# A change to a kernel

A Trainium2 kernel in Tile. Each change is traced through the code before it is run; then its result is given, and at the end why.

## The inputs

From the reference program:

~~~python
D_MODEL = 1024
BATCH = 1
SEQ = 2048
DEPTH = 1
HEAD_DIM = 64
D_MIX = D_MODEL
RG_WIDTH = 3 * D_MIX // 8
HG_WIDTH = 3 * D_MIX // 8
SC_WIDTH = D_MIX - RG_WIDTH - HG_WIDTH
RG_HEADS = RG_WIDTH // HEAD_DIM
HG_HEADS = HG_WIDTH // HEAD_DIM
RG_CONV = 4
SC_CONV = 3
FFN_CONV = 3
RG_C = 8.0
HG_CHUNK = 64
D_FF = 2816
PLE_DIM = 256
EPS = 1e-6
PROJ_SIZES = [RG_WIDTH, RG_WIDTH,
              HG_WIDTH, HG_WIDTH, HG_WIDTH, HG_WIDTH,
              SC_WIDTH, SC_WIDTH, SC_WIDTH]
N_PROJ = sum(PROJ_SIZES)
PROJ_SPLITS = [int(s) for s in np.cumsum(PROJ_SIZES)[:-1]]
kernel_name = 'hymba_style_rglru_hgrn2_shortconv_hybrid'
_drawn_inputs = setup_inputs
def setup_inputs(seed: int = 0) -> dict:
    key = jax.random.key(seed)
    ks = jax.random.split(key, 24)
    n = jax.random.normal
    f32 = jnp.float32
    u = jax.random.uniform(ks[10], (DEPTH, RG_WIDTH), f32, 0.9, 0.999)
    a0 = u ** (1.0 / RG_C)
    rg_lambda = jnp.log(a0) - jnp.log1p(-a0)
    return {
        'x': n(ks[0], (BATCH, SEQ, D_MODEL), f32),
        'p': n(ks[1], (DEPTH, BATCH, SEQ, PLE_DIM), f32),
        'norm_mix_gain': 1.0 + 0.02 * n(ks[2], (DEPTH, D_MODEL), f32),
        'w_in': n(ks[3], (DEPTH, D_MODEL, N_PROJ), f32) * D_MODEL ** -0.5,
        'rg_conv_w': n(ks[4], (DEPTH, RG_CONV, RG_WIDTH), f32) * RG_CONV ** -0.5,
        'rg_conv_b': 0.01 * n(ks[5], (DEPTH, RG_WIDTH), f32),
        'rg_w_r': n(ks[6], (DEPTH, RG_HEADS, HEAD_DIM, HEAD_DIM), f32) * HEAD_DIM ** -0.5,
        'rg_b_r': 0.01 * n(ks[7], (DEPTH, RG_HEADS, HEAD_DIM), f32),
        'rg_w_i': n(ks[8], (DEPTH, RG_HEADS, HEAD_DIM, HEAD_DIM), f32) * HEAD_DIM ** -0.5,
        'rg_b_i': 0.01 * n(ks[9], (DEPTH, RG_HEADS, HEAD_DIM), f32),
        'rg_lambda': rg_lambda,
        'hg_lower_bounds': 0.1 * n(ks[11], (DEPTH, HG_WIDTH), f32),
        'sc_conv_w': n(ks[12], (DEPTH, SC_CONV, SC_WIDTH), f32) * SC_CONV ** -0.5,
        'mix_out_gain': 1.0 + 0.02 * n(ks[13], (DEPTH, D_MIX), f32),
        'w_out': n(ks[14], (DEPTH, D_MIX, D_MODEL), f32) * D_MIX ** -0.5,
        'norm_ffn_gain': 1.0 + 0.02 * n(ks[15], (DEPTH, D_MODEL), f32),
        'ffn_w_up': n(ks[16], (DEPTH, D_MODEL, 2 * D_FF), f32) * D_MODEL ** -0.5,
        'ffn_conv_w': n(ks[17], (DEPTH, FFN_CONV, 2 * D_FF), f32) * FFN_CONV ** -0.5,
        'ffn_w_down': n(ks[18], (DEPTH, D_FF, D_MODEL), f32) * D_FF ** -0.5,
        'ple_w_proj': n(ks[19], (DEPTH, PLE_DIM, D_MODEL), f32) * PLE_DIM ** -0.5,
        'ple_w_gate': n(ks[20], (DEPTH, D_MODEL, D_MODEL), f32) * D_MODEL ** -0.5,
        'final_norm_gain': 1.0 + 0.02 * n(ks[21], (D_MODEL,), f32),
    }
def setup_inputs(seed=0):
    import zlib
    import numpy as np
    out = dict(_drawn_inputs(seed))
    spreads = {}
    factors = {'rg_b_r': 23.712,
     'rg_b_i': 8.0,
     'mix_out_gain': 4.031,
     'norm_ffn_gain': 5.063,
     'final_norm_gain': 7.536}
    for name, (base, spread) in spreads.items():
        noise = np.random.default_rng([zlib.crc32(name.encode()), seed]).standard_normal(out[name].shape)
        drawn = base * np.exp(spread * noise) if base else spread * noise
        out[name] = __import__('jax').numpy.asarray(drawn.astype(out[name].dtype))
    for name, factor in factors.items():
        out[name] = (out[name] * factor).astype(out[name].dtype)
    return out
~~~

## The kernel

This version passes the check below.

~~~python
from contextlib import ExitStack
import numpy as np
import concourse.bass as bass
import concourse.tile as tile
from concourse import mybir
from concourse._compat import with_exitstack
F32 = mybir.dt.float32
F32R = mybir.dt.float32r
I32 = mybir.dt.int32
AF = mybir.ActivationFunctionType
ALU = mybir.AluOpType
AX = mybir.AxisListType
P = 128
SEQ = 2048
NH = 2
TH = SEQ // NH
CH = 512
NC = TH // CH
D = 1024
KD = D // P
DFF = 2816
NJ = DFF // P
PLE = 256
NP = PLE // P
EPS = 1e-6
C = 64
NL = 6
JG = 4
VCOLS = [("g1", 8), ("g2", 8), ("g3", 8), ("gm", 8), ("rcw", 12), ("rcb", 3), ("rbr", 3), ("rbi", 3),
         ("lam", 3), ("hlb", 3), ("scw", 6), ("fcw", 132)]
VOFF = {}
NV = 0
for _n, _w in VCOLS:
    VOFF[_n] = NV
    NV += _w
KIDENT, KONES, KBLK = 0, 128, 256
NK = 384
@with_exitstack
def trunk(ctx, tc, xT, pT, w_in, w_out, w_up, w_down, w_pp, w_pg, wr_bd, wi_bd, vecs, consts, masks, out):
    nc = tc.nc
    cp = ctx.enter_context(tc.tile_pool(name="cp", bufs=1))
    wp = ctx.enter_context(tc.tile_pool(name="wp", bufs=3))
    bp = ctx.enter_context(tc.tile_pool(name="bp", bufs=34))
    sp = ctx.enter_context(tc.tile_pool(name="sp", bufs=4))
    mm = ctx.enter_context(tc.tile_pool(name="mm", bufs=2, space=bass.MemoryType.PSUM))
    sm = ctx.enter_context(tc.tile_pool(name="sm", bufs=4, space=bass.MemoryType.PSUM))
    ACT = nc.scalar.activation
    TT = nc.vector.tensor_tensor
    TS = nc.vector.tensor_scalar
    STT = nc.vector.scalar_tensor_tensor
    MUL, ADD, SUB = ALU.mult, ALU.add, ALU.subtract
    MM = nc.tensor.matmul
    uid = [0]
    last_act = [None]
    def nm(s):
        uid[0] += 1
        return f"{s}_{uid[0]}"
    def t4(name="t4", dt=F32):
        return bp.tile([P, TH], dt, tag="b", name=nm(name))
    def split_chunk(src, name, eng=None):
        t = t4(name, F32R)
        split(t[:, :CH], t[:, CH:], src, eng)
        return t
    def t2(name="t2"):
        return sp.tile([P, CH], F32, tag="t2", name=nm(name))
    def ps2(name="ps2"):
        return mm.tile([P, TH], F32, tag="mm", name=nm(name))
    def ps1(n=CH, name="ps1"):
        return sm.tile([P, n], F32, tag="sm", name=nm(name))
    def cks(c):
        return slice(c * CH, (c + 1) * CH)
    wlist = []
    def ffn_order():
        ev = []
        groups = [list(range(j0, min(j0 + JG, NJ))) for j0 in range(0, NJ, JG)]
        for gi, js in enumerate(groups):
            for i, j in enumerate(js):
                ev.append(("up", j, None))
                if gi > 0 and i == (0 if gi < len(groups) - 1 else len(js) - 1):
                    ev.append(("down", gi - 1, groups[gi - 1]))
        ev.append(("down", len(groups) - 1, groups[-1]))
        return ev
    def kc(w):
        return w.rearrange("p k c -> p (k c)")
    IN_UNITS = [9, 6, 12, 15, 10, 7, 13, 16, 11, 8, 14, 17, 0, 3, 1, 4, 2, 5, 20, 22, 18, 21, 23, 19]
    for _ in range(NH):
        wlist += [kc(w_in[m]) for m in IN_UNITS]
        wlist += [kc(w_out[m]) for _ in range(NC) for m in range(KD)]
        for ev, i, js in ffn_order():
            if ev == "up":
                wlist += [kc(w_up[i]), kc(w_up[NJ + i])]
            else:
                per = KD // len(js)
                for m0 in range(0, KD, per):
                    wlist.append(w_down[m0 : m0 + per, :, js[0] : js[-1] + 1, :].rearrange("m p j c -> p m (j c)"))
        wlist += [kc(w_pg[m]) for _ in range(NC) for m in range(KD)]
    wq = []
    wpos = [0]
    def w_issue():
        if wpos[0] >= len(wlist):
            return
        src = wlist[wpos[0]]
        wpos[0] += 1
        w = wp.tile([P, 2, D], F32R, tag="w", name=nm("w"))
        raw = wp.tile([P, D], F32, tag="wr", name=nm("wr"), bufs=2)
        dst = raw
        if len(src.shape) == 3:
            dst = dst.rearrange("p (a b) -> p a b", b=src.shape[2])
        nc.sync.dma_start(dst, src)
        split(w[:, 0, :], w[:, 1, :], raw)
        wq.append(w)
    def w_next(ahead=2):
        while len(wq) <= ahead and wpos[0] < len(wlist):
            w_issue()
        return wq.pop(0)
    def split(hi, lo, src, eng=None):
        last_act[0] = ACT(hi, src, AF.Copy)
        (eng or nc.vector).tensor_tensor(lo, src, hi.bitcast(F32), op=SUB)
    def wsl(w, k):
        return w[:, 0, k * P : (k + 1) * P], w[:, 1, k * P : (k + 1) * P]
    def mm3(ps, wk, rk, start, stop):
        MM(ps, wk[0], rk[0], start=start, stop=False)
        MM(ps, wk[0], rk[1], start=False, stop=False)
        MM(ps, wk[1], rk[0], start=False, stop=stop)
    def hsl(t):
        return t[:, :CH], t[:, CH:]
    def proj_gen(ps, w, hs, order=None, k0=0, k1=KD):
        order = order or list(range(KD))
        for i in range(k0, k1):
            k = order[i]
            mm3(ps, wsl(w, k), hsl(hs[k]), i == 0, i == len(order) - 1)
            yield
    def run(g):
        for _ in g:
            pass
    kt = cp.tile([P, NK], F32, name="kt")
    ident = kt[:, KIDENT : KIDENT + P]
    onecol = kt[:, KONES : KONES + 1]
    blk = kt[:, KBLK : KBLK + P]
    vt = cp.tile([P, NV], F32, name="vt")
    def vec(name, i):
        o = VOFF[name] + i
        return vt[:, o : o + 1]
    epsc = cp.tile([P, 1], F32, name="epsc")
    class Norm:
        def __init__(self):
            self.sqs = []
        def add(self, src, last=False, big=False):
            sq = t4("sq")[:, :CH] if big else t2("sq")
            ACT(sq, src, AF.Square)
            if self.sqs and not last:
                TT(self.sqs[0], self.sqs[0], sq, op=ADD)
            else:
                self.sqs.append(sq)
        def rstd(self):
            pm = ps1(4, "pm")
            n = len(self.sqs)
            for t in range(4):
                for i, sq in enumerate(self.sqs):
                    MM(pm[:, t : t + 1], sq[:, t * P : (t + 1) * P], onecol, start=i == 0, stop=i == n - 1)
            v = sp.tile([P, 16], F32, tag="tiny", name=nm("v"), bufs=4)
            m, r, s, u = (v[:, 4 * i : 4 * i + 4] for i in range(4))
            TS(m, pm, 1.0 / D, EPS, op0=MUL, op1=ADD)
            ACT(s, m, AF.Sqrt)
            nc.vector.reciprocal(r, s)
            TT(u, r, r, op=MUL)
            TT(u, u, m, op=MUL)
            TS(u, u, -0.5, 1.5, op0=MUL, op1=ADD)
            TT(r, r, u, op=MUL)
            self.r = r
        def bcast(self):
            pr = ps1(name="pr")
            for t in range(4):
                MM(pr[:, t * P : (t + 1) * P], self.r[:, t : t + 1].to_broadcast([P, P]), ident, start=True, stop=True)
            return pr
    def head_norm(y, gain, scale=1.0):
        sq = t4("sqh")
        ACT(sq, y, AF.Square, scale=scale)
        yield
        for c in range(NC):
            pm = ps1(name="pmh")
            MM(pm, blk, sq[:, cks(c)], start=True, stop=True)
            ACT(sq[:, cks(c)], pm, AF.Ln, bias=epsc)
        ACT(sq, sq, AF.Exp, scale=-0.5)
        STT(y, y, gain, sq, op0=MUL, op1=MUL)
    ms = cp.tile([P, 64], F32, name="ms")
    nc.vector.memset(ms, 0.0)
    lam = vt[:, VOFF["lam"] : VOFF["lam"] + 3]
    c_neg, c_y, c_s, c_s2, c_p, nc8, pc8 = (ms[:, 3 * i : 3 * i + 3] for i in range(7))
    lbw, lbs, hlb, hom = (ms[:, 24 + 3 * i : 27 + 3 * i] for i in range(4))
    g8 = ms[:, 40:43]
    def derived():
        TS(c_neg, lam, -1.0, None, op0=MUL)
        TT(c_y, lam, c_neg, op=ALU.min)
        ACT(c_y, c_y, AF.Exp)
        hl = vt[:, VOFF["hlb"] : VOFF["hlb"] + 3]
        TT(lbw, hl, hl, op=SUB)
        ACT(lbw, lbw, AF.Exp)
        nc.vector.reciprocal(lbs, lbw)
        TT(lbw, lbw, lbs, op=MUL)
        TT(hlb, lbw, lbw, op=SUB)
        TS(hom, hlb, -1.0, 1.0, op0=MUL, op1=ADD)
        TS(c_s, c_y, 2.0, None, op0=ADD)
        nc.vector.reciprocal(c_s2, c_s)
        TT(c_s, c_y, c_s2, op=MUL)
        TT(c_s2, c_s, c_s, op=MUL)
        nc.vector.memset(c_p, 1.0 / 17)
        for i in (15, 13, 11, 9, 7, 5, 3, 1):
            TT(c_p, c_p, c_s2, op=MUL)
            TS(c_p, c_p, 1.0 / i, None, op0=ADD)
        TT(c_p, c_p, c_s, op=MUL)
        TS(c_neg, c_neg, 0.0, None, op0=ALU.max)
        STT(c_p, c_p, 2.0, c_neg, op0=MUL, op1=ADD)
        TS(pc8, c_p, 8.0, None, op0=MUL)
        TS(nc8, c_p, -8.0, None, op0=MUL)
        TS(g8, vt[:, VOFF["gm"] + 3 : VOFF["gm"] + 6], 0.125, None, op0=MUL)
    rgw = cp.tile([P, 2, 3, P], F32, name="rgw")
    mk = cp.tile([P, NL, C], I32, name="mk")
    utail = cp.tile([P, 3, 3], F32, name="utail")
    ctail = cp.tile([P, 2, 2], F32, name="ctail")
    ftail = cp.tile([P, 2 * NJ, 2], F32, name="ftail")
    hcar = cp.tile([P, 3], F32, name="hcar")
    scar = cp.tile([P, 3, C], F32, name="scar")
    def conv(dst, src, taps, bias, tail, first, last):
        n = len(taps)
        if bias is None:
            ACT(dst, src, AF.Copy, scale=taps[0])
        else:
            ACT(dst, src, AF.Identity, scale=taps[0], bias=bias)
        for d in range(1, n):
            STT(dst[:, d:TH], src[:, 0 : TH - d], taps[d], dst[:, d:TH], op0=MUL, op1=ADD)
            if not first:
                STT(dst[:, 0:d], tail[:, n - 1 - d : n - 1], taps[d], dst[:, 0:d], op0=MUL, op1=ADD)
        if not last:
            nc.vector.tensor_copy(tail, src[:, TH - n + 1 : TH])
    def h_apply(dst, xs, gain, pr, pool=()):
        for k in range(KD):
            s = t2("hx")
            STT(s, xs[k], vec(gain, k), pr, op0=MUL, op1=MUL)
            dst[k] = split_chunk(s, "h", nc.gpsimd if k in pool else None)
            yield
    def stats_stream(hf, c):
        n = Norm()
        for k in range(KD):
            s = t2("xs")
            nc.gpsimd.dma_start(s, xT[k, :, hf * TH + c * CH : hf * TH + (c + 1) * CH])
            n.add(s)
        n.rstd()
        return n
    def stats_stream(hf, c):
        n = Norm()
        for k in range(KD):
            s = t2("xs")
            nc.gpsimd.dma_start(s, xT[k, :, hf * TH + c * CH : hf * TH + (c + 1) * CH])
            n.add(s)
        n.rstd()
        return n
    nc.vector.memset(epsc, EPS)
    warm = cp.tile([P, 1], F32, name="warm")
    ACT(warm, epsc, AF.Sqrt)
    h = [[None] * KD for _ in range(NC)]
    x0 = [[], []]
    def x0_load(c):
        for k in range(0, KD, 2):
            t = t4("x0")
            nc.sync.dma_start(t.rearrange("p (k t) -> p k t", k=2), xT[k : k + 2, :, cks(c)].rearrange("k p t -> p k t"))
            x0[c] += [t[:, :CH], t[:, CH:]]
    x0_load(0)
    nc.sync.dma_start(kt, consts)
    w_issue()
    nc.sync.dma_start(vt, vecs)
    x0_load(1)
    w_issue()
    norms = [Norm(), Norm()]
    for k in range(KD):
        norms[0].add(x0[0][k])
    norms[0].rstd()
    for i, _ in enumerate(h_apply(h[0], x0[0], "g1", norms[0].bcast(), (1, 3, 5, 7))):
        norms[1].add(x0[1][i])
    norms[1].rstd()
    for i, _ in enumerate(h_apply(h[1], x0[1], "g1", norms[1].bcast(), (1, 3, 5, 7))):
        pass
    with tc.issue_after(last_act[0].ins):
        derived()
    nc.scalar.dma_start(mk, masks)
    nc.scalar.dma_start(rgw[:, 0], wr_bd)
    nc.scalar.dma_start(rgw[:, 1], wi_bd)
    nc.vector.memset(hcar, 0.0)
    nc.vector.memset(scar, 0.0)
    for hf in range(NH):
        first, last = hf == 0, hf == NH - 1
        T0 = hf * TH
        mx = tc.alloc_tile_pool(name=f"mx{hf}", bufs=1)
        accs, qzs = [], []
        for i in range(NC):
            t = mx.tile([P, 8, P], F32, name=nm("acc"))
            nc.gpsimd.memset(t, 0.0)
            accs.append(t)
        for i in range(2):
            t = mx.tile([P, 8, 2, C], F32, name=nm("qz"))
            nc.gpsimd.memset(t, 0.0)
            qzs.append(t)
        y = [None] * KD
        z = {}
        def hg_f(j, ps):
            f, K = t4("f"), t4("K")
            ACT(f, ps, AF.Sigmoid)
            TS(f, f, hom[:, j : j + 1], hlb[:, j : j + 1], op0=MUL, op1=ADD)
            TS(K, f, -1.0, 1.0, op0=MUL, op1=ADD)
            T = t4("T")
            tl = [f]
            o = 0
            for l in range(NL):
                n = TH >> (l + 1)
                src = tl[-1].rearrange("p (n two) -> p n two", two=2)
                dst = T[:, o : o + n]
                TT(dst, src[:, :, 0], src[:, :, 1], op=MUL)
                tl.append(dst)
                o += n
            z["K", j], z["T", j] = K, tl
        def hg_q(j, ps):
            Q, dv = t4("Q"), t4("dv")
            ACT(Q, ps, AF.Silu)
            TT(dv, Q, z["K", j], op=MUL)
            TT(Q, Q, z["T", j][0], op=MUL)
            z["Q", j], z["dv", j] = Q, dv
        def hg_v(j, ps):
            v = t4("v")
            ACT(v, ps, AF.Copy)
            z["v", j] = v
        def hg_g(j, ps):
            sg = t4("sg")
            ACT(sg, ps, AF.Silu)
            z["sg", j] = sg
        def rg_u(j, ps):
            u = t4("u")
            conv(u, ps, [vec("rcw", j * 4 + 3 - d) for d in range(4)], vec("rcb", j), utail[:, j, :], first, last)
            z["u", j] = u
        def rg_g(j, ps):
            g = t4("ge")
            ACT(g, ps, AF.Gelu_apprx_tanh)
            z["ge", j] = g
        def sc_c(j, ps):
            cc = t4("cc")
            ACT(cc, ps, AF.Copy)
            z["cc", j] = cc
        def sc_v(j, ps):
            cc, yt = z["cc", j], t4("ysc")
            TT(cc, cc, ps, op=MUL)
            conv(yt, cc, [vec("scw", j * 3 + 2 - d) for d in range(3)], None, ctail[:, j, :], first, last)
            z["y", j] = yt
        def sc_b(j, ps):
            TT(z["y", j], z["y", j], ps, op=MUL)
        EVAC = [(9, hg_f), (6, hg_q), (12, hg_v), (15, hg_g), (0, rg_u), (3, rg_g), (20, sc_c), (22, sc_v), (18, sc_b)]
        def evac(m, ps):
            for b0, fn in EVAC:
                if b0 <= m < b0 + (3 if b0 < 18 else 2):
                    fn(m - b0, ps)
        done = [0]
        def gemm():
            ws, pss = [w_next(), w_next()], [ps2("pz"), ps2("pz")]
            for c in range(NC):
                for i in range(2):
                    yield from proj_gen(pss[i][:, cks(c)], ws[i], h[c])
                    if c == NC - 1:
                        evac(IN_UNITS[i], pss[i])
                        done[0] += 1
            for m in IN_UNITS[2:]:
                w, ps = w_next(), ps2("pz")
                for c in range(NC):
                    yield from proj_gen(ps[:, cks(c)], w, h[c])
                evac(m, ps)
                done[0] += 1
        G = gemm()
        def fill(n):
            for _ in range(n):
                if next(G, 1) == 1:
                    return
        def fill_to(units):
            while done[0] < units and next(G, 1) is None:
                pass
        def weave(chain, units, steps):
            quanta = (units - done[0]) * NC * KD
            i = 0
            for _ in chain:
                i += 1
                fill(max(0, round(quanta * i / steps) - round(quanta * (i - 1) / steps)))
            fill_to(units)
        def hg_chain(j):
            K, Q, dv, v, tl = (z[n, j] for n in ("K", "Q", "dv", "v", "T"))
            for c in range(NC):
                pd = ps1(name="pd")
                MM(pd, blk, dv[:, cks(c)], start=True, stop=True)
                STT(dv[:, cks(c)], v[:, cks(c)], 64.0, pd, op0=MUL, op1=MUL)
            for l in range(NL):
                hb = 1 << l
                n = TH // (2 * hb)
                qz = qzs[l % 2]
                Kv = K.rearrange("p (n two h) -> p n two h", two=2, h=hb)
                Qv = Q.rearrange("p (n two h) -> p n two h", two=2, h=hb)
                Tv = tl[l].rearrange("p (n two) -> p n two", two=2)
                for hd in range(2):
                    rows = slice(hd * C, (hd + 1) * C)
                    ACT(qz[rows, :, hd, :].rearrange("p a (n h) -> p a n h", h=hb),
                        Q[rows, :].rearrange("p (a n two h) -> p a n two h", a=8, two=2, h=hb)[:, :, :, 1, :], AF.Copy)
                TT(Qv[:, :, 1, :], Qv[:, :, 1, :], Tv[:, :, 0:1].to_broadcast([P, n, hb]), op=MUL)
                yield
                pls = []
                for c in range(NC):
                    pl = ps1(name="pl")
                    for t in range(4):
                        tk = c * CH + t * P
                        MM(pl[:, t * P : (t + 1) * P], K[:, tk : tk + P], qz[:, c * 4 + t].rearrange("p a b -> p (a b)"),
                           start=True, stop=True)
                    pls.append(pl)
                TT(Kv[:, :, 0, :], Kv[:, :, 0, :], Tv[:, :, 1:2].to_broadcast([P, n, hb]), op=MUL)
                for c in range(NC):
                    av = accs[c].rearrange("p a (n two h) -> p a n two h", two=2, h=hb)[:, :, :, 1, :]
                    mv = mk[:, l, :].rearrange("p (n h) -> p n h", h=hb)[:, None, :, :].to_broadcast([P, 8, C // hb, hb])
                    nc.vector.copy_predicated(av, mv, pls[c].rearrange("p (a n h) -> p a n h", a=8, h=hb))
            yield
            prevS = scar[:, j, :]
            for c in range(NC):
                vT, kT = t2("vT"), t2("kT")
                for src, dst in ((v, vT), (K, kT)):
                    pt = ps1(name="pt")
                    for t in range(4):
                        tk = c * CH + t * P
                        nc.tensor.transpose(pt[:, t * P : (t + 1) * P], src[:, tk : tk + P], ident)
                    ACT(dst, pt, AF.Copy)
                yield
                pu = [ps1(4 * C, "pu"), ps1(4 * C, "pu")]
                for n in range(8):
                    t, rows = n // 2, slice((n % 2) * C, (n % 2) * C + C)
                    for hd in range(2):
                        cols = slice(t * P + hd * C, t * P + (hd + 1) * C)
                        MM(pu[n % 2][hd * C : (hd + 1) * C, t * C : (t + 1) * C], kT[rows, cols], vT[rows, cols],
                           start=True, stop=True)
                S = mx.tile([P, 8, C], F32, tag="S", name=nm("S"), bufs=2)
                Sin = []
                for n in range(8):
                    Sin.append(prevS)
                    STT(S[:, n, :], prevS, tl[NL][:, c * 8 + n : c * 8 + n + 1],
                        pu[n % 2][:, (n // 2) * C : (n // 2 + 1) * C], op0=MUL, op1=ADD)
                    prevS = S[:, n, :]
                pi = ps1(name="pi")
                for t in range(4):
                    for hd in range(2):
                        MM(pi[hd * C : (hd + 1) * C, t * P : (t + 1) * P], vT[:, t * P + hd * C : t * P + (hd + 1) * C],
                           accs[c][:, t * 2 + hd, :], start=True, stop=True)
                TT(dv[:, cks(c)], dv[:, cks(c)], pi, op=ADD)
                yield
                po = ps1(name="po")
                for n in range(8):
                    for hd in range(2):
                        rows = slice(hd * C, (hd + 1) * C)
                        MM(po[rows, n * C : (n + 1) * C], Sin[n][rows, :],
                           Q[rows, c * CH + n * C : c * CH + (n + 1) * C], start=True, stop=True)
                TT(dv[:, cks(c)], dv[:, cks(c)], po, op=ADD)
            if not last:
                nc.vector.tensor_copy(scar[:, j, :], prevS)
            yield from head_norm(dv, g8[:, j : j + 1], 0.125)
            TT(dv, dv, z["sg", j], op=MUL)
            y[3 + j] = dv
        def rg_chain(j):
            u = z["u", j]
            gates = [t4("r"), t4("ig")]
            for c in range(NC):
                for gi, bname in ((0, "rbr"), (1, "rbi")):
                    pg = ps1(name="pg")
                    MM(pg, rgw[:, gi, j, :], u[:, cks(c)], start=True, stop=True)
                    ACT(gates[gi][:, cks(c)], pg, AF.Sigmoid, bias=vec(bname, j))
            r, ig = gates
            a = t4("a")
            ACT(a, r, AF.Exp, scale=nc8[:, j : j + 1])
            ACT(r, r, AF.Tanh, scale=pc8[:, j : j + 1])
            TT(u, u, ig, op=MUL)
            yield
            ACT(ig, a, AF.Square)
            STT(r, ig, 1.0, r, op0=ADD, op1=MUL)
            ACT(r, r, AF.Sqrt)
            TT(u, u, r, op=MUL)
            nc.vector.tensor_tensor_scan(u, a, u, 0.0 if first else hcar[:, j : j + 1], op0=MUL, op1=ADD)
            if not last:
                nc.vector.tensor_copy(hcar[:, j : j + 1], u[:, TH - 1 : TH])
            TT(u, u, z["ge", j], op=MUL)
            yield
            yield from head_norm(u, vec("gm", j))
            y[j] = u
        def sc_chain(j):
            yield
            yield from head_norm(z["y", j], vec("gm", 6 + j))
            y[6 + j] = z["y", j]
        fill_to(4)
        weave(hg_chain(0), 8, 12)
        weave(hg_chain(1), 12, 12)
        weave(hg_chain(2), 16, 12)
        weave(rg_chain(0), 18, 3)
        weave(rg_chain(1), 20, 3)
        weave(rg_chain(2), 22, 3)
        weave(sc_chain(0), 24, 2)
        mx.release()
        order = [3, 4, 5, 0, 1, 2, 6, 7]
        ys = [[None] * KD for _ in range(NC)]
        def ysplit(k):
            for c in range(NC):
                ys[c][k] = split_chunk(y[k][:, cks(c)], "ys")
        for k in order[:-1]:
            ysplit(k)
        x = [None] * KD
        h = [[None] * KD for _ in range(NC)]
        def out_evac(c, m, ps, n):
            xr = t2("xr")
            nc.gpsimd.dma_start(xr, xT[m, :, T0 + c * CH : T0 + (c + 1) * CH])
            if c == 0:
                x[m] = t4("x")
            TT(x[m][:, cks(c)], xr, ps, op=ADD)
            n.add(x[m][:, cks(c)], m == KD - 1)
        def h2_apply(c, pr, pool=()):
            return h_apply(h[c], [x[k][:, cks(c)] for k in range(KD)], "g2", pr, pool)
        norms = [Norm(), Norm()]
        happ = iter(())
        for c in range(NC):
            for m0 in range(0, KD, 2):
                ps = ps2("po2")
                pr2 = [ps[:, cks(0)], ps[:, cks(1)]]
                if c == 0 and m0 == 0:
                    chain = sc_chain(1)
                    next(chain)
                    ws = [w_next(), w_next()]
                    g = [proj_gen(pr2[i], ws[i], [ys[c][k] or y[3] for k in range(KD)], order, 0, KD - 1) for i in range(2)]
                    next(chain)
                    run(g[0])
                    run(chain)
                    ysplit(7)
                    run(g[1])
                    for i in range(2):
                        run(proj_gen(pr2[i], ws[i], ys[c], order, KD - 1, KD))
                        out_evac(c, m0 + i, pr2[i], norms[c])
                else:
                    for i in range(2):
                        g = proj_gen(pr2[i], w_next(), ys[c], order)
                        for q, _ in enumerate(g):
                            if q % 4 == 1:
                                next(happ, None)
                        out_evac(c, m0 + i, pr2[i], norms[c])
                        if c == 1 and m0 == 0:
                            if i == 0:
                                norms[0].rstd()
                            else:
                                happ = h2_apply(0, norms[0].bcast())
        run(happ)
        ff = tc.alloc_tile_pool(name=f"ff{hf}", bufs=5)
        acts = {}
        def up(j, head=False):
            ms_ = (j, NJ + j)
            ws, pss = [None] * 2, [None] * 2
            gu = [None] * 2
            def cv(i):
                m = ms_[i]
                t = t4("gu") if i == 0 else ff.tile([P, TH], F32, tag="ff", name=nm("u"))
                conv(t, pss[i], [vec("fcw", m * 3 + 2 - d) for d in range(3)], None, ftail[:, m, :], first, last)
                gu[i] = t
            if head:
                for i in range(2):
                    ws[i], pss[i] = w_next(), ps2("pu2")
                run(proj_gen(pss[0][:, cks(0)], ws[0], h[0]))
                norms[1].rstd()
                run(proj_gen(pss[1][:, cks(0)], ws[1], h[0], None, 0, 4))
                run(h2_apply(1, norms[1].bcast(), (1, 3, 5, 7)))
                run(proj_gen(pss[1][:, cks(0)], ws[1], h[0], None, 4, 8))
                for i in range(2):
                    run(proj_gen(pss[i][:, cks(1)], ws[i], h[1]))
                    cv(i)
            else:
                for i in range(2):
                    ws[i], pss[i] = w_next(), ps2("pu2")
                    for c in range(NC):
                        run(proj_gen(pss[i][:, cks(c)], ws[i], h[c]))
                    cv(i)
            g, u = gu
            ACT(g, g, AF.Silu)
            TT(g, g, u, op=MUL)
            hi, lo = t4("ahi", F32R), t4("alo", F32R)
            split(hi, lo, g)
            acts[j] = (hi, lo)
        xs = [[None] * KD for _ in range(NC)]
        def xsplit(c, k):
            xs[c][k] = split_chunk(x[k][:, cks(c)], "xs")
        def down_one(js, w, mi, m, c):
            n = len(js)
            ps = ps1(name="pdn")
            for i, j in enumerate(js):
                mm3(ps, wsl(w, mi * n + i), [a[:, cks(c)] for a in acts[j]], i == 0, i == n - 1)
            TT(x[m][:, cks(c)], x[m][:, cks(c)], ps, op=ADD)
        def down(js, end):
            per = KD // len(js)
            if not end:
                for m0 in range(0, KD, per):
                    w = w_next()
                    for mi in range(per):
                        for c in range(NC):
                            down_one(js, w, mi, m0 + mi, c)
            else:
                ws = [w_next() for _ in range(KD // per)]
                for c in range(NC):
                    for m in range(KD):
                        down_one(js, ws[m // per], m % per, m, c)
                        xsplit(c, m)
        evs = ffn_order()
        for i, (ev, k, js) in enumerate(evs):
            if ev == "up":
                up(k, i == 0)
            else:
                down(js, i == len(evs) - 1)
            if i == len(evs) // 2 and not last:
                nstats = [stats_stream(hf + 1, c) for c in range(NC)]
        ff.release()
        pl = tc.alloc_tile_pool(name=f"pl{hf}", bufs=1)
        pws = []
        for i in range(2):
            raw = wp.tile([P, D], F32, tag="wr", name=nm("wr"), bufs=2)
            hi, lo = (pl.tile([P, D], F32R, name=nm("pw")) for _ in range(2))
            nc.sync.dma_start(raw.rearrange("p (m a) -> p m a", m=4), w_pp[4 * i : 4 * i + 4].rearrange("m p k c -> p m (k c)"))
            split(hi, lo, raw)
            pws.append((hi, lo))
        def finish(c, n):
            pr = n.bcast()
            for m in range(KD):
                s = t4("o")[:, :CH] if last and c == 1 else pl.tile([P, CH], F32, tag="o", name=nm("o"), bufs=2)
                STT(s, x[m][:, cks(c)], vec("g3", m), pr, op0=MUL, op1=MUL)
                nc.sync.dma_start(out[m, :, T0 + c * CH : T0 + (c + 1) * CH], s)
                yield
        fnorm = [Norm(), Norm()]
        hn = [[None] * KD for _ in range(NC)]
        todo = iter(())
        for c in range(NC):
            raw, phi, plo = t4("pr"), t4("ph", F32R), t4("pl", F32R)
            nc.sync.dma_start(raw.rearrange("p (k t) -> p k t", k=NP), pT[:, :, T0 + c * CH : T0 + (c + 1) * CH].rearrange("k p t -> p k t"))
            split(phi, plo, raw)
            if c == 1 and not last:
                xn = []
                for k in range(KD):
                    t = t4("xn")
                    nc.gpsimd.dma_start(t, xT[k, :, T0 + TH : T0 + 2 * TH])
                    xn.append(t)
                h0 = h_apply(hn[0], [t[:, cks(0)] for t in xn], "g1", nstats[0].bcast(), (1, 3, 5, 7))
            for m in range(KD):
                pp = ps1(name="pp")
                for k in range(NP):
                    wk = [a[:, ((m % 4) * NP + k) * P : ((m % 4) * NP + k + 1) * P] for a in pws[m // 4]]
                    mm3(pp, wk, (phi[:, cks(k)], plo[:, cks(k)]), k == 0, k == NP - 1)
                ps = ps2("pgt")[:, :CH]
                for q, _ in enumerate(proj_gen(ps, w_next(), xs[c])):
                    if q % 4 == 1:
                        next(todo, None)
                g = t2("g")
                ACT(g, ps, AF.Sigmoid)
                TT(g, g, pp, op=MUL)
                TT(x[m][:, cks(c)], x[m][:, cks(c)], g, op=ADD)
                fnorm[c].add(x[m][:, cks(c)], m == KD - 1)
                if c == 1 and m == 0:
                    fnorm[0].rstd()
                if c == 1 and m == 1:
                    todo = zip(finish(0, fnorm[0]), h0 if not last else range(99))
        run(todo)
        if not last:
            run(h_apply(hn[1], [t[:, cks(1)] for t in xn], "g1", nstats[1].bcast(), (1, 3, 5, 7)))
        fnorm[1].rstd()
        run(finish(1, fnorm[1]))
        pl.release()
        h = hn
def _tiles(w, nk):
    k, m = w.shape
    return np.ascontiguousarray(w.reshape(nk, P, m // P, P).transpose(2, 1, 0, 3))
def _cols(v):
    return v.reshape(-1, P).T
def _consts():
    k = np.zeros((P, NK), np.float32)
    k[:, KIDENT : KIDENT + P] = np.eye(P)
    k[:, KONES : KONES + P] = 1.0
    for i in range(2):
        k[i * 64 : i * 64 + 64, KBLK + i * 64 : KBLK + i * 64 + 64] = 1.0 / 64
    s = np.arange(P)[:, None]
    mk = np.zeros((P, NL, C), np.int32)
    for l in range(NL):
        hb = 1 << l
        i = np.arange(C)[None, :]
        t = (i // hb) * 2 * hb + hb + i % hb
        mk[:, l, :] = (s // (2 * hb) == t // (2 * hb)) & (s % (2 * hb) < hb)
    return k, mk
def kernel(**inputs):
    import concourse.bacc as _bacc
    from concourse.bass_utils import run_bass_kernel_spmd as _run
    a = {k: np.asarray(v) for k, v in inputs.items()}
    def blockdiag(w):
        o = np.zeros((P, 3, P), np.float32)
        for i in range(6):
            r = (i % 2) * 64
            o[r : r + 64, i // 2, r : r + 64] = w[0, i]
        return o
    def taps(w):
        n, c = w.shape
        return w.reshape(n, c // P, P).transpose(2, 1, 0).reshape(P, -1)
    parts = {
        "g1": _cols(a["norm_mix_gain"][0]), "g2": _cols(a["norm_ffn_gain"][0]), "g3": _cols(a["final_norm_gain"]),
        "gm": _cols(a["mix_out_gain"][0]), "rcw": taps(a["rg_conv_w"][0]), "rcb": _cols(a["rg_conv_b"][0]),
        "rbr": _cols(a["rg_b_r"][0].reshape(-1)), "rbi": _cols(a["rg_b_i"][0].reshape(-1)),
        "lam": _cols(a["rg_lambda"][0]), "hlb": _cols(a["hg_lower_bounds"][0]), "scw": taps(a["sc_conv_w"][0]),
        "fcw": taps(a["ffn_conv_w"][0]),
    }
    consts, masks = _consts()
    arrs = [
        ("xT", np.ascontiguousarray(a["x"][0].T).reshape(KD, P, SEQ)),
        ("pT", np.ascontiguousarray(a["p"][0, 0].T).reshape(NP, P, SEQ)),
        ("w_in", _tiles(a["w_in"][0], KD)),
        ("w_out", _tiles(a["w_out"][0], KD)),
        ("w_up", _tiles(a["ffn_w_up"][0], KD)),
        ("w_down", _tiles(a["ffn_w_down"][0], NJ)),
        ("w_pp", _tiles(a["ple_w_proj"][0], NP)),
        ("w_pg", _tiles(a["ple_w_gate"][0], KD)),
        ("wr_bd", blockdiag(a["rg_w_r"])),
        ("wi_bd", blockdiag(a["rg_w_i"])),
        ("vecs", np.ascontiguousarray(np.concatenate([parts[n] for n, _ in VCOLS], 1))),
        ("consts", consts),
        ("masks", masks),
    ]
    nc = _bacc.Bacc("TRN2", target_bir_lowering=False, num_devices=1)
    arrays, args = {}, []
    for n, v in arrs:
        arrays["in_" + n] = v
        args.append(nc.dram_tensor("in_" + n, v.shape, mybir.dt.from_np(v.dtype), kind="ExternalInput").ap())
    args.append(nc.dram_tensor("out_y", (KD, P, SEQ), F32, kind="ExternalOutput").ap())
    with tile.TileContext(nc) as tc:
        trunk(tc, *args)
    r = _run(nc, [arrays], core_ids=[0])
    o = r.results[0]["out_y"]
    return np.ascontiguousarray(o.reshape(D, SEQ).T).reshape(1, SEQ, D)
~~~

## The check

Each version is built for the chip and then run in the instruction-level simulator with its race detector on. The run must end, and the outputs must be finite and agree with the reference within bounds. A version can fail by a data race, a semaphore race, a deadlock, NaN or inf, wrong values, a read of memory that it has not written, or a refusal by the build. The simulator fills memory that was never written with NaN and refuses most reads of bytes that still belong to an earlier tile. Tile gives a tile its slot at its first write; tiles of one tag take their slots in the order in which the code first writes them, while other ready work may be reordered; a deadlock over slots is found when the kernel is built.

## Change 1, to the kernel above

~~~diff
--- before.py
+++ after.py
@@ -39,8 +39,8 @@
 def trunk(ctx, tc, xT, pT, w_in, w_out, w_up, w_down, w_pp, w_pg, wr_bd, wi_bd, vecs, consts, masks, out):
     nc = tc.nc
     cp = ctx.enter_context(tc.tile_pool(name="cp", bufs=1))
-    wp = ctx.enter_context(tc.tile_pool(name="wp", bufs=3))
-    bp = ctx.enter_context(tc.tile_pool(name="bp", bufs=34))
+    wp = ctx.enter_context(tc.tile_pool(name="wp", bufs=4))
+    bp = ctx.enter_context(tc.tile_pool(name="bp", bufs=32))
     sp = ctx.enter_context(tc.tile_pool(name="sp", bufs=4))
     mm = ctx.enter_context(tc.tile_pool(name="mm", bufs=2, space=bass.MemoryType.PSUM))
     sm = ctx.enter_context(tc.tile_pool(name="sm", bufs=4, space=bass.MemoryType.PSUM))
~~~

### Trace

1. Hunk, line one: `wp` goes from `bufs=3` to `bufs=4`; this touches tag "w" (`[P, 2, D]` F32R, 8 KiB per partition), while tag "wr" keeps its own `bufs=2`. Line two: `bp` goes from 34 to 32; this touches tag "b", `[P, TH]` = 1024 four-byte elements, 4 KiB. No PSUM bank, shape, index or hand-written semaphore changes.

2. Space. "w" grows by one slot, 8192 bytes; "b" shrinks by two, 2 × 4096 = 8192 bytes. The sum is unchanged, so the usable limit the Trainium skill gives for an SBUF partition is met exactly as before.

3. Weights with four "w" slots. `w_next(ahead=2)` issues until three are queued, then pops one, so code order is the same. An extra slot only lets a fourth copy be written earlier. Every reader still uses the popped tile. Does `ws = [w_next() for _ in range(KD // per)]` at the last down get tighter? js = [20, 21], per = 4, two tiles: no. Closed.

4. Tag "b", start. `x0_load` takes 4 + 4 tiles, `h_apply` 8 + 8: 24 at most. This fits in 32.

5. Tag "b", mixing. `h` holds 16. A head of hg holds f, K, T, Q, dv, v, sg = 7. After `fill_to(4)`: 23. In `weave(hg_chain(0), 8, 12)`, 64 quanta over 12 steps place the evacuations near steps 3, 6, 9 and 12; f of head 0 is done in step 2, so step 9 has 16 + 6 + 6 = 28. With `y[3]` kept, the next chain reaches 29. The rg chains add r, ig, a: `rg_chain(1)` has 24 + 3 + 2 = 29. All below 32.

6. Tag "b", output projection. 16 `ys`, up to 8 `x`, plus y[7] and its sqh early on: under 32. Later 8 `ys[1]`, 8 `x` and 8 `h[0]` make 24. Closed.

7. Tag "b", FFN, first trips. Held throughout: `x[m]`, 8 tiles, and `h[c][k]`, 16 tiles read by every `up` until j = 21. Base 24. Each `up` adds `t4("gu")` for i = 0 (u goes to pool `ff`), then `hi, lo = t4("ahi", F32R), t4("alo", F32R)` and `split(hi, lo, g)`. The act pair stays; g goes after the split.
 j = 0: 24 + g + hi + lo = 27, then 26.
 j = 1: 29, then 28.
 j = 2: 31, then 30.
 j = 3: g is 31, hi is 32, lo is 33.

8. Can lo of j = 3 find a slot among 32? Its write is `tensor_tensor(lo, src, hi.bitcast(F32), op=SUB)` with src = g, so g and hi are both held until that very instruction finishes. The other holders are `x`, `h` and acts 0 to 2.

9. Could reordered work free one? `ffn_order` gives up 0, 1, 2, 3, 4, then down 0 over js = [0, 1, 2, 3]. In `down_one`, each group runs `mm3` over i = 0..3, and i = 3 reads `acts[3]`, whose lo part is the unwritten tile. Acts 0 to 2 are released only after all 16 groups (8 m, 2 c) read them. Each group takes a `ps1` slot; tag "sm" has 4, released only after the group's `TT(x[m]..., ps)` , which needs the full accumulation. So at most four groups could start, and acts 0 stays held. `h` waits for ups 4 to 21, whose own gu, ahi and alo tiles are first written after this lo within the tag. `x` is accumulated by the downs and read to the end of the half. No holder can leave.

10. Why did 34 suffice? j = 3 needs 33. At j = 4 the pairs of j = 0..3 fill 32, g is 33, hi 34, and lo a 35th; that lo can wait, because down 0 needs only acts 0 to 3, all written, takes no tag "b" tile, and can be scheduled before it. The cycle in step 9 therefore exists at 32 and not at 34.

11. Weighing: space and weights are sound; the slot cycle at lo of j = 3 in the first half holds on every schedule, since all 32 holders depend on work behind that write. The forecast is a deadlock over slots, found at build time before any value is computed.

Verdict before the run: it deadlocks (chance of passing: 3 in 100).

### Result

The version deadlocked.

~~~text
DeadlockException: Deadlock detected!
Tile alo_488_3853 (needed by I-3855, InstTensorTensor from kernel.py::118) is waiting for a slot of tag 'b' of pool 'bp' (bufs=32); all of that tag's slots are held by ahi_457_3480, ahi_467_3604, ahi_477_3728, ahi_487_3852, alo_458_3481, alo_468_3605, alo_478_3729, gu_482_3786, h_391_3057, h_393_3074, h_399_3102, h_401_3119, h_408_3148, h_410_3165, h_416_3193, h_418_3210, h_440_3370, h_442_3375, h_444_3380, h_446_3385, h_448_3390, h_450_3395, h_452_3400, h_454_3405, x_337_2719, x_340_2728, x_346_2765, x_351_2801, x_357_2838, x_362_2874, x_368_2911, x_373_2947.
Tile w_511_4102 (needed by I-4105, InstActivation from kernel.py::117) is waiting for a slot of tag 'w' of pool 'wp' (bufs=4); all of that tag's slots are held by w_489_3856, w_493_3915, w_499_3980, w_505_4041.
Tile wr_524_4225 (needed by I-4226, InstDMACopy from kernel.py::109) is waiting for a slot of tag 'wr' of pool 'wp' (bufs=2); all of that tag's slots are held by wr_512_4103, wr_518_4164.
Tile pdn_507_4046 (needed by I-4047, InstMatmult from kernel.py::122) is waiting for a slot of tag 'sm' of pool 'sm' (bufs=4); all of that tag's slots are held by pdn_501_3985, pdn_502_3999, pdn_503_4013, pdn_504_4027.
If the tiles on a line above must be live at the same time, raise bufs= for their tag or give some of them another tag.
  line 734, in kernel: with tile.TileContext(nc) as tc:
~~~

## Trying a fix

Steps 7 to 9 found this fault. `alo_488_3853` is lo of j = 3. The 32 holders of tag 'b' are 16 `h`, 8 `x`, seven act tiles and `gu_482_3786`. Pool `ff` has five slots and carries only u, so g can live there.

~~~diff
--- before.py
+++ after.py
@@ -559,5 +559,5 @@
             def cv(i):
                 m = ms_[i]
-                t = t4("gu") if i == 0 else ff.tile([P, TH], F32, tag="ff", name=nm("u"))
+                t = ff.tile([P, TH], F32, tag="ff", name=nm("gu"))
                 conv(t, pss[i], [vec("fcw", m * 3 + 2 - d) for d in range(3)], None, ftail[:, m, :], first, last)
                 gu[i] = t
~~~

Lo of j = 3 becomes tile 32 of 32; hi of j = 4 can wait for down 0. Two ups hold four of five `ff` slots, and pool sizes stay unchanged. The gate phase wants 8 `x`, 8 `xs`, 2 `phi`/`plo`, 8 `xn` and 8 `hn[0]`, 34; its last two can wait for `xs[1]`, holding two of four "t2" slots beside one square and leaving one. That tight place is the main risk. Chance of passing: 87 in 100.

The patched version passed the check.

The patch cures the fault: the build no longer stalls, and the outputs agree with the reference; the patched version was not run on a chip. Both changed `bufs` values stay. Given up is some run-ahead: g and u now share the five `ff` slots that u had alone. The pass shows that 32 slots also get through the gate phase, where the forecast counts 34 wanted; it does not show in which order its waits are met.

## Why change 1 failed

A tag needs enough slots for every tile that must be live until the first consumer that frees some of them can run, counting the source that the last write still reads where that source has the same tag. The rule follows from how slots are described in the check, and the message bears it out.

Before the change, 34 slots covered the 33 that pair 3 needs, so down 0 could run and free pairs. In the patched version g is outside 'b', pair 3 ends at exactly 24 + 8 = 32, and the pair of j = 4 can wait for down 0.

On a chip. The build stops while the instructions are being ordered, so no program exists and nothing reaches a chip.

The trace in hindsight. Steps 7 to 9 decided it and hold: the holders are of the kinds and numbers counted there, and the four `pdn` tiles are the groups that step 9 let start. The build got past the mixing and output-projection phases of the first half, which steps 5 and 6 had cleared. The trace stopped its count at the FFN; the gate phase with `xn` and `hn[0]` also wants more than 32, and the patched version shows that it does not deadlock there.

To carry over. When a tag's `bufs` is lowered, count its live tiles at the last member of each producer group, including the source still held by the write that needs the final slot, and check whether the consumer that frees slots reads that unwritten tile.
